# A change to a kernel

A Trainium2 kernel in Tile. Each change is traced through the code before it is run; then its result is given, and at the end why.

## The inputs

From the reference program:

~~~python
D_MODEL = 1024
BATCH = 1
SEQ = 1024
DEPTH = 2
N_A_LAYERS = DEPTH // 2
N_B_LAYERS = DEPTH - N_A_LAYERS
RET_HEADS = 4
RET_QK_DIM = 256
RET_V_DIM = 512
RET_WIDTH = RET_HEADS * RET_V_DIM
RET_QK_WIDTH = RET_HEADS * RET_QK_DIM
RET_CHUNK = 128
ROPE_BASE = 10000.0
SB_HEADS = 8
SB_QK_DIM = 128
SB_V_DIM = 256
SB_QK_WIDTH = SB_HEADS * SB_QK_DIM
SB_WIDTH = SB_HEADS * SB_V_DIM
SB_BLOCK = 128
EPS = 1e-6
kernel_name = "yoco_retention_stickbreaking_hybrid"
_drawn_inputs = setup_inputs
def setup_inputs(seed: int = 0) -> dict:
    key = jax.random.key(seed)
    ks = jax.random.split(key, 12)
    d = D_MODEL
    ret_in_cols = 2 * RET_QK_WIDTH + 2 * RET_WIDTH
    sb_in_cols = SB_QK_WIDTH + SB_WIDTH
    kv_cols = SB_QK_WIDTH + SB_WIDTH
    def gain(k, shape):
        return 1.0 + 0.02 * jax.random.normal(k, shape, jnp.float32)
    def dense(k, shape, fan_in):
        return jax.random.normal(k, shape, jnp.float32) * (fan_in ** -0.5)
    return {
        "x": jax.random.normal(ks[0], (BATCH, SEQ, d), jnp.float32),
        "ret_norm_pre": gain(ks[1], (N_A_LAYERS, d)),
        "ret_w_in": dense(ks[2], (N_A_LAYERS, d, ret_in_cols), d),
        "ret_w_out": dense(ks[3], (N_A_LAYERS, RET_WIDTH, d), RET_WIDTH),
        "ret_norm_post": gain(ks[4], (N_A_LAYERS, d)),
        "kv_norm": gain(ks[5], (d,)),
        "w_kv": dense(ks[6], (d, kv_cols), d),
        "sb_norm_pre": gain(ks[7], (N_B_LAYERS, d)),
        "sb_w_in": dense(ks[8], (N_B_LAYERS, d, sb_in_cols), d),
        "sb_w_out": dense(ks[9], (N_B_LAYERS, SB_WIDTH, d), SB_WIDTH),
        "sb_norm_post": gain(ks[10], (N_B_LAYERS, d)),
    }
def setup_inputs(seed=0):
    import zlib
    import numpy as np
    out = dict(_drawn_inputs(seed))
    spreads = {}
    factors = {'ret_norm_post': 3.309, 'kv_norm': 4.223, 'sb_norm_pre': 4.375, 'sb_norm_post': 5.052}
    for name, (base, spread) in spreads.items():
        noise = np.random.default_rng([zlib.crc32(name.encode()), seed]).standard_normal(out[name].shape)
        drawn = base * np.exp(spread * noise) if base else spread * noise
        out[name] = __import__('jax').numpy.asarray(drawn.astype(out[name].dtype))
    for name, factor in factors.items():
        out[name] = (out[name] * factor).astype(out[name].dtype)
    return out
~~~

## The kernel

This version passes the check below. Parts that the changes do not touch are left out, as marked.

~~~python
import math
from contextlib import ExitStack
import numpy as np
import concourse.bass as bass
import concourse.tile as tile
from concourse import mybir
from concourse._compat import with_exitstack
F32 = mybir.dt.float32
F32R = mybir.dt.float32r
AF = mybir.ActivationFunctionType
ALU = mybir.AluOpType
D = 1024
SEQ = 1024
HT = 512
NH = 4
QK = 256
VD = 512
NPAIR = 4
EPS = 1e-6
GAMMA = [math.exp(math.log1p(-(2.0 ** (-5.0 - h)))) for h in range(NH)]
SKEW = 2
LEAD = 2
QSCALE = 1.0 / math.sqrt(128.0)
G_PRE, G_POST, G_KV, G_SB, G_SBPOST = range(5)
@with_exitstack
def trunk(ctx, tc, xT, wts, gains, trig, ident_in, cols, out):
    nc = tc.nc
    sb = ctx.enter_context(tc.tile_pool(name="sb", bufs=1))
    ps = ctx.enter_context(tc.tile_pool(name="ps", bufs=1, space=bass.MemoryType.PSUM))
    dr = ctx.enter_context(tc.tile_pool(name="dr", bufs=1, space=bass.MemoryType.DRAM))
    BUFS = dict(xh=8, tab=2, wraw=6, whl=3, S=2, qk=1, v=4, vo=4, oT=1, A=5, sgn=2, AT=3,
                ko=2, sg=4, f2=6, acc=2, small=24, col=8, sc0=1, sc1=1, sc2=1, sc3=1, ma=2, mb=2, z=2, o=2)
    cnt = [0]
    def S(tag, shape, dt=F32):
        cnt[0] += 1
        return sb.tile([128] + list(shape), dt, tag=tag, name=f"{tag}{cnt[0]}", bufs=BUFS[tag])
    def PS(tag):
        cnt[0] += 1
        return ps.tile([128, 512], F32, tag=tag, name=f"p{tag}{cnt[0]}", bufs=BUFS[tag])
    def DRAM(name, dt):
        return dr.tile([128, 1024], dt, tag=name, name=name)
    def hl(tag):
        return S(tag, [2, 512], F32R)
    def f32(ap):
        return ap.bitcast(F32)
    def dma(dst, src, eng=nc.sync):
        eng.dma_start(dst.bitcast(F32), src.bitcast(F32))
    keep = tc.keep_in_program_order
    V, A_, G, MM = nc.vector, nc.scalar, nc.gpsimd, nc.tensor.matmul
    gn = sb.tile([128, 48], F32, name="gn")
    dma(gn[:, 0:40], gains)
    cc = sb.tile([128, 32], F32, name="cc")
    mhalf = sb.tile([128, 8], F32, name="mhalf")
    V.memset(mhalf[:], -0.5)
    warm = sb.tile([128, 8], F32, name="warm")
    A_.activation(warm[:], mhalf[:], AF.Sigmoid)
    ident = sb.tile([128, 128], F32, name="ident")
    identr = sb.tile([128, 128], F32R, name="identr")
    onesr = sb.tile([128, 128], F32R, name="onesr")
    ones = sb.tile([128, 128], F32, name="ones")
    V.memset(ones[:], 1.0)
    banks4 = ("ma", "ma", "mb", "mb")
    def late_constants():
        dma(ident[:], ident_in)
        dma(cc[:], cols)
        V.tensor_copy(identr[:], ident[:])
        V.tensor_copy(onesr[:], ones[:])
    def gcol(which, c):
        return gn[:, which * 8 + c:which * 8 + c + 1]
    def unit(idx, gain=None):
        w = S("whl", [2, 1024], F32R)
        for c in range(2):
            o = 512 * c
            raw = S("wraw", [512])
            dma(raw[:], wts[idx, :, o:o + 512])
            for a, b, g in [(p[0] - o, p[1] - o, p[2]) for p in gain if o <= p[0] < o + 512] if gain else [(0, 512, None)]:
                split((w[:, 0, o + a:o + b], w[:, 1, o + a:o + b]), raw[:, a:b], g)
        return w
    def mm3(p, lh, ll, rh, rl, start, stop, goes_on=False):
        kw = dict(skip_group_check=True) if goes_on else {}
        MM(p, lh, rh, start=start, stop=False, **kw)
        MM(p, lh, rl, start=False, stop=False, **kw)
        MM(p, ll, rh, start=False, stop=stop, **kw)
    class Chunks(list):
        def __init__(self, chunks, pre=None):
            super().__init__(chunks)
            self.pre = pre
        def __getitem__(self, i):
            x = super().__getitem__(i)
            return Chunks(x, None if i.start else self.pre) if isinstance(i, slice) else x
        def __add__(self, other):
            turn = self[-2]
            def both():
                other.pre()
                turn()
            return Chunks(list(self)[:-2] + [both, self[-1]] + list(other), self.pre)
    def ahead(n, make):
        box = {}
        def get(u):
            if u < n and u not in box:
                box[u] = make(u)
            return box.get(u)
        return get
    def proj(base, xh, typ, evac, gain=None):
        box = {}
        get = ahead(4, lambda kk: unit(base + kk, gain(kk) if gain else None))
        def chunk(j):
            kk, half, c = j // 4, j // 2 % 2, j % 2
            i = 2 * kk + c
            if j == 0:
                box["b"] = [PS(n) for n in banks4]
            w, x, banks = get(kk), xh[i], box["b"]
            if j % 4 == LEAD:
                get(kk + 1)
            for b in (2 * half, 2 * half + 1):
                bl = slice(128 * b, 128 * b + 128)
                if typ == "N":
                    n = slice(512 * c + 128 * b, 512 * c + 128 * b + 128)
                    mm3(banks[b][:], w[:, 0, n], w[:, 1, n], x[:, 0, :], x[:, 1, :], i == 0, i == 7)
                else:
                    n = slice(512 * c, 512 * c + 512)
                    mm3(banks[b][:], x[:, 0, bl], x[:, 1, bl], w[:, 0, n], w[:, 1, n], i == 0, i == 7)
            if j >= 12 and c:
                evac(2 * half, banks)
        return Chunks([lambda j=j: chunk(j) for j in range(16)], lambda: get(0))
    def outproj(base, oT, y_d, first, acc=None, tags=None):
        box = {}
        get = ahead(4, lambda ng: unit(base + ng))
        def sum_so_far(c):
            y = S("f2", [512])
            if not first:
                dma(y[:], y_d[c])
            return y
        sums = ahead(8, sum_so_far)
        def chunk(j):
            c, half = divmod(j, 2)
            ng, b = divmod(c, 2)
            w = get(ng)
            if j % 4 == LEAD:
                get(ng + 1)
            if half == 0:
                box["p"] = PS(tags[c % 4] if tags and c < 4 else banks4[c % 4])
                sums(c)
                if not first:
                    sums(c + 1)
                    sums(c + 2)
            p, y = box["p"], sums(c)
            for e in (2 * half, 2 * half + 1):
                n = slice(256 * e + 128 * b, 256 * e + 128 * b + 128)
                mm3(p[:], w[:, 0, n], w[:, 1, n], oT()[e][:, 0, :], oT()[e][:, 1, :], e == 0, e == 3)
            if half == 0:
                return
            if first:
                A_.activation(y[:], p[:], AF.Copy)
            else:
                V.tensor_tensor(y[:], p[:], y[:], ALU.add)
            dma(y_d[c], y[:])
            if acc is not None:
                sumsq(acc, y[:], c)
        return Chunks([lambda j=j: chunk(j) for j in range(16)], lambda: get(0))
    def merge(main, *sides, nxt=None):
        done = [0] * len(sides)
        for i, m in enumerate(main):
            if nxt and nxt.pre and i == len(main) - 2:
                nxt.pre()
            m()
            for k, (steps, lead, tail) in enumerate(sides):
                n = len(main) - lead - tail
                upto = min(len(steps), len(steps) * max(0, i + 1 - lead) // n)
                while done[k] < upto:
                    steps[done[k]]()
                    done[k] += 1
    def sumsq(acc, src, c):
        if c == 0:
            acc.append(S("acc", [512]))
            A_.activation(acc[0][:], src, AF.Square)
        else:
            t = S("f2", [512])
            A_.activation(t[:], src, AF.Square)
            G.tensor_tensor(acc[0][:], acc[0][:], t[:], ALU.add)
    def rstd_col(acc):
        p = PS("z")
        for b in range(4):
            MM(p[:, b:b + 1], acc[:, 128 * b:128 * b + 128], ones[:, 0:1], start=True, stop=True)
        ms = S("small", [4])
        V.tensor_scalar(ms[:], p[:, 0:4], 1.0 / D, EPS, ALU.mult, ALU.add)
        col = S("col", [4])
        G.tensor_tensor(col[:], ms[:], mhalf[:, 0:4], ALU.pow)
        return col
    def diag(col):
        d = hl("sgn")
        for b in range(4):
            n = slice(128 * b, 128 * b + 128)
            V.tensor_scalar(d[:, 0, n], ident[:], col[:, b:b + 1], None, ALU.mult)
            V.scalar_tensor_tensor(d[:, 1, n], ident[:], col[:, b:b + 1], f32(d[:, 0, n]), ALU.mult, ALU.subtract)
        return d
    def keep_row(d):
        p = PS("z")
        for l in range(2):
            MM(p[:], onesr[:], d[:, l, :], start=l == 0, stop=l == 1)
        row = S("acc", [512])
        A_.activation(row[:], p[:], AF.Copy)
        return row
    def split(dst, src, scale=None):
        if scale is None:
            A_.activation(dst[0], src, AF.Copy)
            V.tensor_tensor(dst[1], src, f32(dst[0]), ALU.subtract)
        else:
            A_.activation(dst[0], src, AF.Copy, scale=scale)
            V.scalar_tensor_tensor(dst[1], src, scale, f32(dst[0]), ALU.mult, ALU.subtract)
    def flat(x):
        return x[:, :, :].rearrange("p a b -> p (a b)")
    st_d = [[DRAM(f"st{h}{d}", F32R) for d in range(2)] for h in range(NH)]
    y_d = [[dr.tile([128, 512], F32, tag=f"y{t}{c}", name=f"y{t}{c}") for c in range(8)] for t in range(2)]
    h_d = [[DRAM(f"h{t}{c}", F32) for c in range(4)] for t in range(2)]
    k_d = [DRAM(f"k{h}", F32R) for h in range(8)]
    v_d = [[DRAM(f"v{p}{b}", F32R) for b in range(4)] for p in range(NPAIR)]
    class Ctx:
        pass
    xp = xT.rearrange("(c k p) t -> k p c t", c=2, k=4, p=128)
    def a_load(t, i, tag):
        raw = S(tag, [1024])
        dma(raw[:].rearrange("p (c t) -> p c t", c=2), xp[i][:, :, HT * t:HT * t + HT])
        return raw
    def a_prep(t):
        X = Ctx()
        X.xh, X.T, X.raw = [None] * 8, [None] * 4, [None] * 4
        X.cos, X.sin = S("tab", [512]), S("tab", [512])
        def tables():
            dma(X.cos[:], trig[0, :, HT * t:HT * t + HT])
            dma(X.sin[:], trig[1, :, HT * t:HT * t + HT])
        tags = ["A"] * 5 + ["AT"] * 3
        def norm(k):
            i, c = k % 4, k // 4
            if t and c == 0:
                X.raw[i] = a_load(t, i, "S")
                if i == 3:
                    tables()
            src = X.raw[i][:, 512 * c:512 * c + 512]
            V.scalar_tensor_tensor(src, src, gcol(G_PRE, k), X.row[:], ALU.mult, ALU.mult)
            x = X.xh[k] = hl("xh")
            split((x[:, 0, :], x[:, 1, :]), src)
        def sums(i):
            raw = X.raw[i]
            q = [raw[:, 256 * n:256 * n + 256] for n in range(4)]
            X.T[i] = []
            a, b = S("f2", [2, 256]), S("f2", [2, 256])
            V.tensor_tensor(a[:, 0], q[0], q[1], ALU.subtract)
            V.tensor_tensor(a[:, 1], q[2], a[:, 0], ALU.subtract)
            V.tensor_tensor(b[:, 0], q[2], q[0], ALU.subtract)
            V.tensor_tensor(b[:, 1], q[3], a[:, 1], ALU.subtract)
            for f in (a, b):
                x = S(tags.pop(0), [2, 2, 256], F32R)
                split((x[:, :, 0, :], x[:, :, 1, :]), f[:])
                X.T[i] += [x[:, 0], x[:, 1]]
        if t:
            return X, [f for i in range(4) for f in (lambda i=i: norm(i), lambda i=i: norm(4 + i), lambda i=i: sums(i))]
        first = Ctx()
        first.xh = [None] * 8
        def load(k):
            i, c = k % 4, k // 4
# ... lines 262 to 265 left out
            if k == 0:
                first.o = S("oT", [4, 2, 512], F32R)
            if k == 4:
                first.o = S("qk", [4, 2, 512], F32R)
            x = first.xh[k] = first.o[:, k % 4]
            split((x[:, 0, :], x[:, 1, :]), src, gcol(G_PRE, k))
            if k == 0:
                first.acc = S("acc", [512])
                A_.activation(first.acc[:], src, AF.Square)
            else:
                f = S("f2", [512])
                A_.activation(f[:], src, AF.Square)
                V.tensor_tensor(first.acc[:], first.acc[:], f[:], ALU.add)
        def stat1():
            tables()
            first.col = rstd_col(first.acc)
        def stat2():
            first.d = diag(first.col)
        def stat3():
            X.row = keep_row(first.d)
        return X, first, [lambda k=k: load(k) for k in range(8)], \
            [stat1, stat2, stat3] + [lambda k=k: norm(k) for k in range(8)], [lambda i=i: sums(i) for i in range(4)]
    def a_stats(t):
        box = {}
        def sq(i):
            for k in (2 * i - 2, 2 * i - 1):
                if k < 0:
                    continue
                raw = box[k]
                if k == 0:
                    box["acc"] = S("acc", [512])
                    A_.activation(box["acc"][:], raw[:], AF.Square)
                else:
                    A_.activation(raw[:], raw[:], AF.Square)
                    G.tensor_tensor(box["acc"][:], box["acc"][:], raw[:], ALU.add)
            for k in (2 * i, 2 * i + 1):
                if k < 8:
                    raw = box[k] = S("sg", [512])
                    dma(raw[:], xT[128 * k:128 * k + 128, HT * t:HT * t + HT])
        def col():
            box["col"] = rstd_col(box["acc"])
        def dia():
            box["d"] = diag(box["col"])
        def row():
            rowh[0] = keep_row(box["d"])
# ... lines 311 to 321 left out
    class AHead:
        def __init__(self, t, h, X):
            self.t, self.h, self.X, self.base = t, h, X, 16 * h
        def qk(self):
# ... lines 326 to 335 left out
        def vput(self, tb, src, c):
            x = self.v[tb] = hl("v")
            split((x[:, 0, :], x[:, 1, :]), src, c)
        def gput(self, tb, src):
            g = self.sg[tb] = S("sg", [512])
            A_.activation(g[:], src, AF.Sigmoid)
            V.tensor_tensor(g[:], src, g[:], ALU.mult)
        def first_v(self, X):
            self.v = [None] * 4
            def evac(n, bv):
                vc = S("small", [4])
                V.tensor_tensor(vc[:], X.col[:], cc[:, 4 * self.h:4 * self.h + 4], ALU.mult)
                for b in (n, n + 1):
                    self.vput(b, bv[b][:], vc[:, b:b + 1])
            return proj(self.base + 4, X.xh, "V", evac)
        def first_g(self):
            self.sg = [None] * 4
            def evac(n, bg):
                for b in (n, n + 1):
                    self.gput(b, bg[b][:])
            return proj(self.base + 8, self.X.xh, "V", evac)
        def vg(self):
            X, base, h = self.X, self.base, self.h
            self.v, self.sg = [None] * 4, [None] * 4
            box = {"S": [None, None]}
            def left(n, i):
                w = S("whl", [2, 1024], F32R)
                if n == 5:
# ... lines 364 to 366 left out
                    def load(which, kk):
                        raw = S("wraw", [512])
                        dma(raw[:], wts[base + 4 + 4 * which + kk, :, cl])
                        return raw[:]
# ... lines 371 to 390 left out
                return w
            def right(n, kt, tb):
                tl = slice(128 * tb, 128 * tb + 128)
                if n in (1, 2, 3):
                    x, o = X.xh[kt + (0 if n == 1 else 4)], 0 if n == 3 else 256
                    return [x[:, l, o + 128 * tb:o + 128 * tb + 128] for l in range(2)]
                return [X.T[kt][{5: 0, 6: 1, 7: 2, 4: 3}[n]][:, l, tl] for l in range(2)]
            def copy(p):
                c = S("f2", [512])
                A_.activation(c[:], p[:], AF.Copy)
                return c
            def plus(c, p):
                V.tensor_tensor(c[:], p[:], c[:], ALU.add)
                return c[:]
# ... lines 405 to 438 left out
            return Chunks([lambda n=n, i=i, kk=kk: chunk(n, i, kk) for n, i in order for kk in range(2)], lambda: get(0))
        def out(self, y_d, acc=None, tags=None):
            return outproj(self.base + 12, lambda: self.oT, y_d, self.h == 0, acc, tags)
        def scores(self):
# ... lines 443 to 481 left out
            def state_in():
                for d in range(2):
                    s = hl("ko")
                    dma(flat(s), st_d[h][d][:])
                    self.state.append(s)
# ... lines 487 to 508 left out
            def normed():
                ib, p, r, nb = late.pop(0)
                if ib % 2 == 0:
                    self.on2 = S("sgn", [1024])
                on = self.on2[:, 512 * (ib % 2):512 * (ib % 2) + 512]
                A_.activation(on, p[:], AF.Identity, scale=r[:], bias=nb[:])
                self.on.append(on)
# ... lines 516 to 521 left out
        def begin(self):
            steps = self.mix()
            self.left = steps[self.nmix:]
            return steps[:self.nmix]
        def rest(self):
            return self.left if self.nmix else self.mix()
        def tail(self):
            return self.rest() + self.gate(), 1, 4
        def gate(self):
            o = S("qk" if self.h == NH - 1 else "oT", [4, 2, 512], F32R)
            self.oT = [o[:, e] for e in range(4)]
            def step(ib):
                on = self.on[ib]
                V.tensor_tensor(on, on, self.sg[ib][:], ALU.mult)
                pt = PS("z")
                il = slice(128 * ib, 128 * ib + 128)
                for e in range(4):
                    nc.tensor.transpose(pt[:, 128 * e:128 * e + 128], on[:, 128 * e:128 * e + 128], ident[:])
                split((o[:, :, 0, il], o[:, :, 1, il]), pt[:].rearrange("p (e n) -> p e n", e=4))
            return [lambda ib=ib: step(ib) for ib in range(4)]
    def a_post(t, y_d, acc):
        box = {}
        def stat1():
            box["col"] = rstd_col(acc[0])
        def stat2():
            box["d"] = diag(box["col"])
        def row():
            box["rows"] = keep_row(box["d"])
            box["acc"] = S("acc", [512])
        def load(k):
            y, raw = box[k] = pair(k) if t else (S("vo", [512]), S("vo", [512]))
            dma(y[:], y_d[k])
            dma(raw[:], xT[128 * k:128 * k + 128, HT * t:HT * t + HT])
        def add(k):
            c2, c = divmod(k, 2)
            y, raw = box[k]
            V.scalar_tensor_tensor(y[:], y[:], gcol(G_POST, k), box["rows"][:], ALU.mult, ALU.mult)
            (V if t else G).tensor_tensor(y[:], y[:], raw[:], ALU.add)
            dma(h_d[t][c2][:, 512 * c:512 * c + 512], y[:])
        def square(k):
            y, raw = box[k]
            if k == 0:
                A_.activation(box["acc"][:], y[:], AF.Square)
            else:
                A_.activation(raw[:], y[:], AF.Square)
                G.tensor_tensor(box["acc"][:], box["acc"][:], raw[:], ALU.add)
        def stat3():
            colh[t] = rstd_col(box["acc"])
        return [stat1, stat2, row] + in_turn(8, 3 if t else 0, load, add, square) + [stat3]
    def in_turn(n, lead, load, add, square=None):
        def step(k):
            if k == 0:
                for i in range(lead):
# ... lines 575 to 583 left out
    def pair(k):
        if k % 3 == 2:
            return S("tab", [512]), S("tab", [512])
        x = S("S", [2, 512])
        return x[:, 0], x[:, 1]
    def c_prep(t):
        X = Ctx()
        X.xh = [None] * 8
        box = {}
        def load(k):
            c2, c = divmod(k, 2)
            if c == 0:
                raw = box["raw"] = S("A", [2, 512])
                dma(flat(raw), h_d[t][c2][:])
                V.tensor_tensor(raw[:], raw[:], rowh[0][:].unsqueeze(1).broadcast_to([128, 2, 512]), ALU.mult)
            x = X.xh[k] = hl("xh")
            split((x[:, 0, :], x[:, 1, :]), box["raw"][:, c])
        return X, [lambda k=k: load(k) for k in range(8)]
    def c_stats(t):
        box = {}
        def dia():
            box["d"] = diag(colh[t])
        def row():
            rowh[0] = keep_row(box["d"])
        return [dia, row]
    def gkq(kk):
        return [(512 * c + 256 * s, 512 * c + 256 * s + 256, gcol((G_KV, G_SB)[s], 2 * kk + c))
                for c in range(2) for s in range(2)]
    def gone(which):
        return lambda kk: [(512 * c, 512 * c + 512, gcol(which, 2 * kk + c)) for c in range(2)]
    class CPair:
        def __init__(self, t, pr, X):
            self.t, self.pr, self.X, self.base, self.off = t, pr, X, 64 + 16 * pr, HT * t
            self.oT = [None] * 4
            self.A = [[], []]
# ... lines 619 to 632 left out
            def evac(n, bv):
                for b in (n, n + 1):
                    x = S("v", [2, 2, 256], F32R)
                    pv = bv[b][:].rearrange("p (h e) -> p h e", h=2)
                    split((x[:, :, 0, :], x[:, :, 1, :]), pv)
                    self.v.append(x)
                    if self.t == 0:
                        dma(v_d[self.pr][b][:], x[:].rearrange("p h l e -> p (h l e)"))
            return proj(self.base + 4, self.X.xh, "V", evac, gone(G_KV))
        def gproj(self):
            self.sg = []
            def evac(n, bg):
                for b in (n, n + 1):
                    g = S("sg", [512])
                    A_.activation(g[:], bg[b][:], AF.Sigmoid)
                    V.tensor_tensor(g[:], bg[b][:], g[:], ALU.mult)
                    self.sg.append(g)
            return proj(self.base + 8, self.X.xh, "N", evac, gone(G_SB))
        def out(self, y_d, acc=None):
            return outproj(self.base + 12, lambda: self.oT, y_d, self.pr == 0, acc)
        def rows(self, hh):
            box = {}
            def row(tb, part):
# ... lines 656 to 660 left out
                W = off + w
# ... lines 662 to 678 left out
        def tail(self):
            self.gate0()
            st, gate = self.mix(1)
            return st + [gate], 3, 1
        def mix(self, hh):
# ... lines 684 to 686 left out
            box = {}
            def turn(i):
                own, s = blocks[i]
                t0 = s if own else 0
# ... lines 691 to 703 left out
            def mul(i):
# ... lines 705 to 709 left out
                for e in range(2):
                    el = slice(128 * e, 128 * e + 128)
                    mm3(box["po"][e][:, tl], vh[:, el], vl[:, el], at[i][:, 0, tl], at[i][:, 1, tl], i == 0, i == nb - 1)
            def step(i):
                if i < nb:
                    turn(i)
                if i >= SKEW:
                    mul(i - SKEW)
# ... lines 718 to 725 left out
            return [lambda i=i: step(i) for i in range(nb + SKEW)], gate
    def c_post(t, y_d, acc):
        box = {}
        def stat1():
            box["col"] = rstd_col(acc[0])
        def stat2():
            box["d"] = diag(box["col"])
        def row():
            box["rows"] = keep_row(box["d"])
        def load(k):
            c2, c = divmod(k, 2)
            y, raw = box[k] = pair(k)
            dma(y[:], y_d[k])
            dma(raw[:], h_d[t][c2][:, 512 * c:512 * c + 512])
        def add(k):
            y, raw = box[k]
            V.scalar_tensor_tensor(y[:], y[:], gcol(G_SBPOST, k), box["rows"][:], ALU.mult, ALU.mult)
            V.tensor_tensor(y[:], y[:], raw[:], ALU.add)
            dma(out[128 * k:128 * k + 128, HT * t:HT * t + HT], y[:])
        return [stat1, stat2, row] + in_turn(8, 2, load, add)
    def finish(t, P, y_d):
        w = [[None, None] for _ in range(4)]
        hs, y, acc, box = [], [], S("acc", [512]), {}
# ... lines 749 to 757 left out
        def fetch():
            f = S("oT", [8, 512])
            for c in range(8):
                dma(f[:, c], y_d[c])
                y.append(f[:, c])
# ... lines 763 to 788 left out
        def row(th):
            box["row"] = PS("z")
            MM(box["row"][:, :256], ones[:], box["d"][:, :256], start=True, stop=True)
        def write(th, k):
            tl = slice(256 * th, 256 * th + 256)
            h = hs[k // 2][:, 512 * (k % 2) + 256 * th:512 * (k % 2) + 256 * th + 256]
            V.scalar_tensor_tensor(y[k][:, tl], y[k][:, tl], gcol(G_SBPOST, k), box["row"][:, :256], ALU.mult, ALU.mult)
            (G if th == 0 or k in (0, 2, 4) else V).tensor_tensor(y[k][:, tl], y[k][:, tl], h, ALU.add)
            dma(out[128 * k:128 * k + 128, HT * t + 256 * th:HT * t + 256 * th + 256], y[k][:, tl])
        def post(th):
            return [lambda: col(th), lambda: row(th)] + [lambda k=k: write(th, k) for k in range(8)]
# ... lines 800 to 802 left out
    def run():
        phases = [("A", 0), ("A", 1), ("C", 0), ("C", 1)]
        X, first, load, norm, sums = a_prep(0)
        post, pend = [], []
        def go(main, sides=None):
            if pend:
                m, s = pend.pop()
                merge(m, *(s() if s else []), nxt=main)
            if main is not None:
                pend.append((main, sides))
        for ip, (kind, t) in enumerate(phases):
            yd, last = y_d[ip % 2], None
            nxt = phases[ip + 1] if ip + 1 < len(phases) else None
            n0, n1, n2 = 4, 5, 2
            post3 = [post[:n0], post[n0:n0 + n1], post[n0 + n1:n0 + n1 + n2], post[n0 + n1 + n2:]]
# ... lines 818 to 820 left out
            for u in range(4):
                if kind == "A":
                    H = AHead(t, u, X)
                    if u == 0 and ip == 0:
                        main = H.first_v(first)
                        load[0]()
                        for k in range(8):
# ... lines 828 to 833 left out
                            if k > 2:
                                norm[k - 3]()
                        go(H.qk(), lambda: [(norm[5:], 0, 4)])
                        go(H.first_g(), lambda H=H: [(H.scores(), 6, 0), (sums, 0, 6)])
                        H.nmix = 0
                        last = H
                        continue
                    elif u == 0:
                        go(H.qk())
                    else:
                        n = 7 if ip == 0 and u == 1 else 8
                        go(H.qk(), lambda L=last, n=n: [(L.rest(), 0, n), (L.gate(), 18 - n, 2)])
                        held = last.out(yd, None, None if u < 3 else ("ma",) * 4)
                        go(held if u < 3 else held[:4],
                           lambda H=H, L=last, u=u, side=(pre if u == 2 and nxt[0] == "A" else post[:5] if u == 1 else post[7:10] if u == 2 else pre, 0, 2 if u < 3 else 0):
                           [(L.give, 0, 12 if u < 3 else 0), side, (H.scores(), 5, 1) if u < 3 else ([], 0, 0)])
                        held = held[4:]
                    H.nmix = 3 if t else 2
                    go(H.vg(), lambda H=H, u=u, more=post[5:7] if u == 1 else post[10:] if u == 2 else []:
                       [([], 0, 0) if 0 < u < 3 else (H.scores(), 3, 15), (H.begin(), 20, 0), (more, 4, 8)])
                    last = H
                else:
                    P = CPair(t, u, X)
                    if u == 0:
                        go(P.kqproj())
                        go(P.vproj(), lambda P=P: [(P.rows(0), 2, 0), (post3[0], 5, 0)])
                    else:
                        def ends(L=last, more=post3[2] if u == 1 else []):
                            L.gate0()
                            st, gate = L.mix(1)
                            return [(st + [gate], 6, 2), (more, 0, 4)]
                        go(P.kqproj(), ends)
                        held = last.out(yd)
                        if u < 3:
                            go(held + P.vproj(), lambda P=P, more=(post3[3], 4, 0) if u == 1 else (pre, 8, 8): [(P.rows(0), 4, 8), more])
                        else:
                            go(P.vproj(), lambda P=P: [(P.rows(0), 4, 4)])
                    def weigh(P=P, u=u):
                        st, gate = P.mix(0)
                        P.gate0 = gate
                        return [(st + P.rows(1), 5 if u == 0 else 0, 0), (post3[1] if u == 0 else [], 2, 0)]
                    go(P.gproj(), weigh)
                    last = P
            acc = []
            if nxt:
                go(held, lambda L=last: [L.tail(), (load[:n], 0, 0)])
                X, load = (a_prep if nxt[0] == "A" else c_prep)(nxt[1])
                X.row = rowh[0]
                n = len(load) // 2
                go(last.out(yd, acc), lambda L=last, load=load, n=n: [(L.give if kind == "A" else [], 0, 12), (load[n:], 0, 4)])
                post = (a_post if kind == "A" else c_post)(t, yd, acc)
            else:
                go(None)
                prep, fetch, (first, second), post = finish(t, last, yd)
                merge(held, last.tail(), (prep, 0, 0))
                fetch()
                merge(first)
                merge(second, (post(0), 1, 1))
                for s in post(1):
                    s()
    with tc.manual_schedule(engines={mybir.EngineType.DVE}):
        run()
def _shape_constants():
    half = QK // 2
    inv = (np.float32(1.0) / (np.float32(10000.0) ** (np.arange(half, dtype=np.float32) / np.float32(half)))).astype(np.float32)
    ang = (np.arange(SEQ, dtype=np.float32)[None, :] * inv[:, None]).astype(np.float32)
    trig = np.stack([np.cos(ang.astype(np.float64)), np.sin(ang.astype(np.float64))]).astype(np.float32)
    cols = np.zeros((128, 32), np.float64)
    p = np.arange(128, dtype=np.float64)
    for h in range(NH):
        for b in range(4):
            lg = math.log1p(-(2.0 ** (-5.0 - h)))
            t = 128 * b + p
            cols[:, 4 * h + b] = np.exp(-lg * t)
            cols[:, 16 + 4 * h + b] = EPS * 256.0 * np.exp(-2.0 * lg * t)
    return trig, np.eye(128, dtype=np.float32), cols.astype(np.float32)
def _in_units(w):
    return w.reshape(4, 2, 128, 512).transpose(0, 2, 1, 3).reshape(4, 128, 1024)
def _out_units(w):
    return w.reshape(4, 128, 4, 256).transpose(2, 1, 0, 3).reshape(4, 128, 1024)
def kernel(x, ret_norm_pre, ret_w_in, ret_w_out, ret_norm_post, kv_norm, w_kv,
           sb_norm_pre, sb_w_in, sb_w_out, sb_norm_post):
    import concourse.bacc as bacc
    from concourse.bass_utils import run_bass_kernel_spmd
    x = np.asarray(x)
    wi, wo = np.asarray(ret_w_in)[0], np.asarray(ret_w_out)[0]
    wk, si, so = np.asarray(w_kv), np.asarray(sb_w_in)[0], np.asarray(sb_w_out)[0]
    units = []
    for h in range(NH):
        a, b = 256 * h, 512 * h
        units += [_in_units(np.concatenate([wi[:, a:a + 256], wi[:, 1024 + a:1280 + a]], axis=1)),
                  _in_units(wi[:, 2048 + b:2560 + b]), _in_units(wi[:, 4096 + b:4608 + b]),
                  _out_units(wo[b:b + 512])]
    for p in range(NPAIR):
        a, b = 256 * p, 512 * p
        units += [_in_units(np.concatenate([wk[:, a:a + 256], si[:, a:a + 256]], axis=1)),
                  _in_units(wk[:, 1024 + b:1536 + b]), _in_units(si[:, 1024 + b:1536 + b]),
                  _out_units(so[b:b + 512])]
    gains = np.stack([np.asarray(g).reshape(8, 128) for g in
                      (ret_norm_pre, ret_norm_post, kv_norm, sb_norm_pre, sb_norm_post)])
    trig, ident, cols = _shape_constants()
    ins = {
        "xT": np.ascontiguousarray(x[0].T),
        "wts": np.ascontiguousarray(np.concatenate(units)),
        "gains": np.ascontiguousarray(gains.transpose(2, 0, 1).reshape(128, 40)),
        "trig": trig,
        "ident": ident,
        "cols": cols,
    }
    nc = bacc.Bacc("TRN2", target_bir_lowering=False, num_devices=1, dynamic_dma_scratch_size=1024)
    arrays, args = {}, []
    for name, a in ins.items():
        arrays[f"in_{name}_dram"] = a
        args.append(nc.dram_tensor(f"in_{name}_dram", a.shape, mybir.dt.from_np(a.dtype), kind="ExternalInput").ap())
    args.append(nc.dram_tensor("out_0_dram", (D, SEQ), F32, kind="ExternalOutput").ap())
    with tile.TileContext(nc) as tc:
        trunk(tc, *args)
    r = run_bass_kernel_spmd(nc, [arrays], core_ids=[0])
    return np.ascontiguousarray(r.results[0]["out_0_dram"].T)[None]
~~~

## The check

Each version is built for the chip and then run in the instruction-level simulator with its race detector on. The run must end, and the outputs must be finite and agree with the reference within bounds. A version can fail by a data race, a semaphore race, a deadlock, NaN or inf, wrong values, a read of memory that it has not written, or a refusal by the build. The simulator fills memory that was never written with NaN and refuses most reads of bytes that still belong to an earlier tile. Tile gives a tile its slot at its first write; tiles of one tag take their slots in the order in which the code first writes them, while other ready work may be reordered; a deadlock over slots is found when the kernel is built.

## Change 1, to the kernel above

~~~diff
--- before.py
+++ after.py
@@ -22,9 +22,343 @@
 LEAD = 2
 QSCALE = 1.0 / math.sqrt(128.0)
 G_PRE, G_POST, G_KV, G_SB, G_SBPOST = range(5)
+PEE, ACTE, DVEE, POOLE, SPE = range(5)
+ENGINES = ("tensor", "scalar", "vector", "gpsimd", "sync")
+LAG = {(PEE, ACTE): 37, (PEE, DVEE): 38, (PEE, SPE): 31, (PEE, POOLE): 60,
+       (ACTE, PEE): 53, (ACTE, DVEE): 33, (ACTE, POOLE): 68, (ACTE, SPE): 26,
+       (DVEE, PEE): 55, (DVEE, ACTE): 34, (DVEE, POOLE): 79, (DVEE, SPE): 28,
+       (POOLE, PEE): 55, (POOLE, ACTE): 33, (POOLE, DVEE): 34, (POOLE, SPE): 27,
+       (SPE, PEE): 40, (SPE, ACTE): 23, (SPE, DVEE): 24, (SPE, POOLE): 73}
+OVERLAP = (0, 100, 80, 45, 0)
+DMA_SPARE = 300.0
+class Tile:
+    def __init__(self, pool, shape, dt, name, tag=None, bufs=None, psum=False, dram=False):
+        self.pool, self.shape, self.dt, self.name, self.tag, self.bufs = pool, list(shape), dt, name, tag, bufs
+        self.psum, self.dram = psum, dram
+        self.real, self.log, self.users, self.left = None, [], 0, 0
+        self.at = None
+        n = math.prod(self.shape[1:])
+        self.grain = 64 if n > 64 else 1
+        self.view = View(self, (), np.arange(n, dtype=np.int32).reshape([1] + self.shape[1:]))
+    def ap(self):
+        if self.real is None:
+            kw = dict(tag=self.tag, bufs=self.bufs) if self.bufs else {}
+            self.real = self.pool.tile(self.shape, self.dt, name=self.name, **kw)
+        return self.real
+class View:
+    def __init__(self, tile, chain, cells):
+        self.tile, self.chain, self.cells = tile, chain, cells
+    def _to(self, step, cells):
+        return View(self.tile, self.chain + (step,), cells)
+    def __getitem__(self, k):
+        ks = k if isinstance(k, tuple) else (k,)
+        return self._to(("__getitem__", (k,), {}), self.cells[(slice(None),) + ks[1:]])
+    def bitcast(self, dt):
+        return self._to(("bitcast", (dt,), {}), self.cells)
+    def unsqueeze(self, n):
+        return self._to(("unsqueeze", (n,), {}), np.expand_dims(self.cells, n))
+    def broadcast_to(self, shape):
+        return self._to(("broadcast_to", (shape,), {}), self.cells)
+    def rearrange(self, how, **kw):
+        left, right = how.split("->")
+        a, b = _groups(left), _groups(right)
+        sizes = dict(kw)
+        x = self.cells
+        for g, n in zip(a, x.shape):
+            known = math.prod(sizes[v] for v in g if v in sizes and v != "p")
+            free = [v for v in g if v not in sizes]
+            if free:
+                sizes[free[0]] = n // known
+        names = [v for g in a for v in g]
+        x = x.reshape([sizes[v] for v in names])
+        x = x.transpose([names.index(v) for g in b for v in g])
+        x = x.reshape([math.prod(sizes[v] for v in g) for g in b])
+        return self._to(("rearrange", (how,), kw), x)
+    def mask(self):
+        t = self.tile
+        if t.psum:
+            return 1
+        m = 0
+        for c in np.unique(self.cells // t.grain):
+            m |= 1 << int(c)
+        return m
+    def size(self):
+        return self.cells.size
+    def ap(self):
+        x = self.tile.ap()
+        for name, a, kw in self.chain:
+            x = x[a[0]] if name == "__getitem__" else getattr(x, name)(*a, **kw)
+        return x
+def _groups(t):
+    out, inner = [], None
+    for w in t.replace("(", " ( ").replace(")", " ) ").split():
+        if w == "(":
+            inner = []
+        elif w == ")":
+            out.append(inner)
+            inner = None
+        elif inner is not None:
+            inner.append(w)
+        else:
+            out.append([w])
+    return out
+def _real(x):
+    return x.ap() if isinstance(x, View) else x
+class Op:
+    pass
+class Recorder:
+    def __init__(self, nc):
+        self.nc, self.ops, self.last_weights = nc, [], None
+        for e, name in enumerate(ENGINES):
+            setattr(self, name, Engine(self, e, name))
+    def tile(self, pool, shape, dt, name, **kw):
+        return Tile(pool, shape, dt, name, **kw).view
+    def add(self, engine, method, args, kw):
+        o = Op()
+        o.i, o.engine, o.method, o.args, o.kw = len(self.ops), engine, method, args, kw
+        views = [x for x in list(args) + list(kw.values()) if isinstance(x, View)]
+        out = args[0]
+        o.deps, o.tiles = set(), []
+        for x in views:
+            if x.tile not in o.tiles:
+                o.tiles.append(x.tile)
+        for x in views:
+            t, m, w = x.tile, x.mask(), x is out
+            for j, jm, jw in t.log:
+                if jm & m and (w or jw):
+                    o.deps.add(j)
+        for x in views:
+            t, m, w = x.tile, x.mask(), x is out
+            if w:
+                t.log = [(j, jm & ~m, jw) for j, jm, jw in t.log if jm & ~m]
+            t.log.append((o.i, m, w))
+        o.deps.discard(o.i)
+        self.cost(o, out, [x for x in views if x is not out])
+        for t in o.tiles:
+            t.users += 1
+        self.ops.append(o)
+    def cost(self, o, out, ins):
+        e, m, kw = o.engine, o.method, o.kw
+        n = out.size() if isinstance(out, View) else ins[0].size()
+        psum = any(x.tile.psum for x in ins)
+        small = sum(1 for x in ins[1:] if x.size() <= 4 < n)
+        o.port, o.step = False, 0
+        if e == SPE:
+            o.bytes, o.store = n * 512, not isinstance(out, View) or out.tile.dram
+            o.took = 385
+            return
+        if e == PEE:
+            fp = ins[0].tile.dt == F32 and m == "transpose"
+            w = (id(ins[0].tile), ins[0].chain) if m == "matmul" else (id(ins[0].tile), 0)
+            key = (ins[0].tile.name, int(ins[0].cells.flat[0]))
+            new, self.last_weights = key != self.last_weights, key
+            if m == "transpose":
+                pace = 109 if fp else 62
+            elif ins[0].tile.dt == F32:
+                pace = 224 if n == 1 else 1.6 * n
+            else:
+                pace = n * 0.4434 if n >= 256 else max(n * 0.4434, 112 if new else 57)
+            o.step, o.took = pace, pace + 162
+            return
+        if e == ACTE:
+            base = 171 + 0.833 * n if psum else 212 + 0.805 * n
+            o.took = base + (80 if small == 1 else 180 if small else 0)
+        elif e == DVEE:
+            if m == "tensor_tensor_scan":
+                o.took, o.port = 225 + 2.0 * n, True
+            elif m in ("tensor_tensor", "scalar_tensor_tensor"):
+                two = sum(1 for x in ins if x.size() > 4) > 1
+                o.port = two and not psum
+                o.took = (208 if m[0] == "s" and not psum else 147) + 1.046 * n
+            elif m == "bn_stats":
+                o.took = 692
+            else:
+                o.took = 140 + 1.05 * n
+        else:
+            o.port = True
+            if m == "affine_select":
+                o.took = 180 + 0.89 * n
+            elif kw.get("op") == ALU.pow or ALU.pow in o.args:
+                o.took = 390 + 160 * n
+            else:
+                o.took = 186 + 2.16 * n
+        o.step = o.took - OVERLAP[e]
+    def emit(self, order):
+        for o in order:
+            f = getattr(getattr(self.nc, ENGINES[o.engine]), o.method)
+            f(*[_real(a) for a in o.args], **{k: _real(v) for k, v in o.kw.items()})
+class Engine:
+    def __init__(self, rec, e, name):
+        self._rec, self._e, self._name = rec, e, name
+    def __getattr__(self, method):
+        return lambda *a, **kw: self._rec.add(self._e, method, a, kw)
+class Plan:
+    def __init__(self, ops):
+        self.ops = ops
+        n = len(ops)
+        self.succ = [[] for _ in ops]
+        for o in ops:
+            for j in o.deps:
+                self.succ[j].append(o.i)
+        users, self.turn = {}, {}
+        for o in ops:
+            o.gets, o.puts = [], []
+            for t in o.tiles:
+                if t.bufs:
+                    if t not in users:
+                        users[t] = []
+                        o.gets.append(t)
+                        self.turn.setdefault(t.tag, []).append(t)
+                    users[t].append(o.i)
+        self.users = users
+        self.reuse = [[] for _ in ops]
+        for seq in self.turn.values():
+            for k in range(seq[0].bufs, len(seq)):
+                first = users[seq[k]][0]
+                ends = sorted((users[t] for t in seq[:k]), key=lambda u: u[-1])
+                for j in ends[k - seq[0].bufs]:
+                    if j < first:
+                        self.reuse[j].append(first)
+        for tag, seq in self.turn.items():
+            marks = sorted([(users[t][0], 1) for t in seq] + [(users[t][-1] + 0.5, -1) for t in seq])
+            live = 0
+            for at, d in marks:
+                live += d
+                if live > seq[0].bufs and d > 0: print('over', tag, live, at, ops[int(at)].method, [t.name for t in ops[int(at)].tiles], {t.name: (users[t][0], users[t][-1]) for t in seq if users[t][0] <= at <= users[t][-1]})
+    def limits(self, when, end):
+        late = [0.0] * len(self.ops)
+        for o in reversed(self.ops):
+            x = when[o.i] if o.engine == PEE else end
+            took = 2800 if o.engine == SPE else o.took
+            for j in self.succ[o.i]:
+                x = min(x, late[j] - took - 40)
+            for j in self.reuse[o.i]:
+                x = min(x, late[j] - took - 40)
+            late[o.i] = x
+        return late
+    def run(self, late, look=True):
+        ops = self.ops
+        n = len(ops)
+        need = [len(o.deps) for o in ops]
+        ready = [0.0] * n
+        end = [0.0] * n
+        start = [0.0] * n
+        waiting = [[] for _ in ENGINES]
+        pe = [o.i for o in ops if o.engine == PEE]
+        at_pe = 0
+        free = [0.0] * 5
+        port = {DVEE: 0.0, POOLE: 0.0}
+        server = 0.0
+        slots = {tag: [0.0] * seq[0].bufs for tag, seq in self.turn.items()}
+        next_turn = {tag: 0 for tag in self.turn}
+        left = {t: len(u) for t, u in self.users.items()}
+        last = dict.fromkeys(self.users, 0.0)
+        for o in ops:
+            if not need[o.i] and o.engine != PEE:
+                waiting[o.engine].append(o.i)
+        order = []
+        def possible(i):
+            o = ops[i]
+            r = ready[i]
+            for t in o.gets:
+                s = slots[t.tag]
+                if not s or self.turn[t.tag][next_turn[t.tag]] is not t:
+                    return None
+                m = min(s) + 35
+                if m > r:
+                    r = m
+            return r
+        def best(e):
+            if e == PEE:
+                if at_pe == len(pe) or need[pe[at_pe]]:
+                    return None
+                r = possible(pe[at_pe])
+                return None if r is None else (max(r, free[e]), pe[at_pe])
+            c = []
+            for i in waiting[e]:
+                r = possible(i)
+                if r is not None:
+                    c.append((max(r, free[e]), late[i], i))
+            if not c:
+                return None
+            t0 = min(c)[0]
+            t, l, i = min((x for x in c if x[0] <= t0 + 30), key=lambda x: (x[1], x[2]))
+            if look:
+                step = 385 if e == SPE else ops[i].step
+                for x in c:
+                    if t < x[0] < t + step and x[1] < l and x[1] < t + step:
+                        if l > x[0] + (385 if e == SPE else ops[x[2]].step):
+                            t, l, i = x
+                            step = 385 if e == SPE else ops[i].step
+            return t, i
+        while len(order) < n:
+            pick = None
+            for e in range(5):
+                b = best(e)
+                if b and (pick is None or b < pick):
+                    pick = b
+            assert pick, "nothing can go on"
+            t, i = pick
+            o = ops[i]
+            e = o.engine
+            if e == SPE:
+                server = max(t + 1200, server) + o.bytes / 300.0
+                end[i] = server + (217 if o.store else 717) + DMA_SPARE
+                free[e] = t + 385
+            else:
+                took = o.took
+                if o.port:
+                    other = POOLE if e == DVEE else DVEE
+                    if port[other] > t:
+                        took += port[other] - t
+                    port[e] = t + took - 60
+                end[i] = t + took
+                free[e] = t + (o.step if e == PEE else took - OVERLAP[e])
+            start[i] = t
+            order.append(i)
+            if e == PEE:
+                at_pe += 1
+            else:
+                waiting[e].remove(i)
+            for tl in o.gets:
+                s = slots[tl.tag]
+                s.remove(min(s))
+                next_turn[tl.tag] += 1
+            for tl in o.tiles:
+                if tl.bufs:
+                    left[tl] -= 1
+                    last[tl] = max(last[tl], end[i])
+                    if not left[tl]:
+                        slots[tl.tag].append(last[tl])
+            for j in self.succ[i]:
+                need[j] -= 1
+                ready[j] = max(ready[j], end[i] + (LAG[e, ops[j].engine] if e != ops[j].engine else 20 if e == SPE else 0))
+                if not need[j] and ops[j].engine != PEE:
+                    waiting[ops[j].engine].append(j)
+        return order, start, end
+    def best(self, rounds=3):
+        ops = self.ops
+        when, t = [0.0] * len(ops), 6000.0
+        for o in ops:
+            if o.engine == PEE:
+                when[o.i] = t
+                t += o.step
+        found = None
+        for _ in range(rounds):
+            late = self.limits(when, t + 9000.0)
+            order, start, end = self.run(late)
+            if found is None or max(end) < found[0]:
+                found = (max(end), order, start)
+            for o in ops:
+                if o.engine == PEE:
+                    when[o.i] = start[o.i]
+                    t = start[o.i]
+            print('sched', max(end), 'last pe', t)
+        return found
 @with_exitstack
 def trunk(ctx, tc, xT, wts, gains, trig, ident_in, cols, out):
-    nc = tc.nc
+    rec = Recorder(tc.nc)
+    nc = rec
     sb = ctx.enter_context(tc.tile_pool(name="sb", bufs=1))
     ps = ctx.enter_context(tc.tile_pool(name="ps", bufs=1, space=bass.MemoryType.PSUM))
     dr = ctx.enter_context(tc.tile_pool(name="dr", bufs=1, space=bass.MemoryType.DRAM))
@@ -33,31 +367,30 @@
     cnt = [0]
     def S(tag, shape, dt=F32):
         cnt[0] += 1
-        return sb.tile([128] + list(shape), dt, tag=tag, name=f"{tag}{cnt[0]}", bufs=BUFS[tag])
+        return rec.tile(sb, [128] + list(shape), dt, f"{tag}{cnt[0]}", tag=tag, bufs=BUFS[tag])
     def PS(tag):
         cnt[0] += 1
-        return ps.tile([128, 512], F32, tag=tag, name=f"p{tag}{cnt[0]}", bufs=BUFS[tag])
+        return rec.tile(ps, [128, 512], F32, f"p{tag}{cnt[0]}", tag=tag, bufs=BUFS[tag], psum=True)
     def DRAM(name, dt):
-        return dr.tile([128, 1024], dt, tag=name, name=name)
+        return rec.tile(dr, [128, 1024], dt, name, dram=True)
     def hl(tag):
         return S(tag, [2, 512], F32R)
     def f32(ap):
         return ap.bitcast(F32)
     def dma(dst, src, eng=nc.sync):
         eng.dma_start(dst.bitcast(F32), src.bitcast(F32))
-    keep = tc.keep_in_program_order
     V, A_, G, MM = nc.vector, nc.scalar, nc.gpsimd, nc.tensor.matmul
-    gn = sb.tile([128, 48], F32, name="gn")
+    gn = rec.tile(sb, [128, 48], F32, "gn")
     dma(gn[:, 0:40], gains)
-    cc = sb.tile([128, 32], F32, name="cc")
-    mhalf = sb.tile([128, 8], F32, name="mhalf")
+    cc = rec.tile(sb, [128, 32], F32, "cc")
+    mhalf = rec.tile(sb, [128, 8], F32, "mhalf")
     V.memset(mhalf[:], -0.5)
-    warm = sb.tile([128, 8], F32, name="warm")
+    warm = rec.tile(sb, [128, 8], F32, "warm")
     A_.activation(warm[:], mhalf[:], AF.Sigmoid)
-    ident = sb.tile([128, 128], F32, name="ident")
-    identr = sb.tile([128, 128], F32R, name="identr")
-    onesr = sb.tile([128, 128], F32R, name="onesr")
-    ones = sb.tile([128, 128], F32, name="ones")
+    ident = rec.tile(sb, [128, 128], F32, "ident")
+    identr = rec.tile(sb, [128, 128], F32R, "identr")
+    onesr = rec.tile(sb, [128, 128], F32R, "onesr")
+    ones = rec.tile(sb, [128, 128], F32, "ones")
     V.memset(ones[:], 1.0)
     banks4 = ("ma", "ma", "mb", "mb")
     def late_constants():
@@ -211,7 +544,7 @@
     def flat(x):
         return x[:, :, :].rearrange("p a b -> p (a b)")
     st_d = [[DRAM(f"st{h}{d}", F32R) for d in range(2)] for h in range(NH)]
-    y_d = [[dr.tile([128, 512], F32, tag=f"y{t}{c}", name=f"y{t}{c}") for c in range(8)] for t in range(2)]
+    y_d = [[rec.tile(dr, [128, 512], F32, f"y{t}{c}", dram=True) for c in range(8)] for t in range(2)]
     h_d = [[DRAM(f"h{t}{c}", F32) for c in range(4)] for t in range(2)]
     k_d = [DRAM(f"k{h}", F32R) for h in range(8)]
     v_d = [[DRAM(f"v{p}{b}", F32R) for b in range(4)] for p in range(NPAIR)]
@@ -891,8 +1224,10 @@
                 merge(second, (post(0), 1, 1))
                 for s in post(1):
                     s()
-    with tc.manual_schedule(engines={mybir.EngineType.DVE}):
-        run()
+    run()
+    end, order, start = Plan(rec.ops).best()
+    with tc.manual_schedule():
+        rec.emit([rec.ops[i] for i in order])
 def _shape_constants():
     half = QK // 2
     inv = (np.float32(1.0) / (np.float32(10000.0) ** (np.arange(half, dtype=np.float32) / np.float32(half)))).astype(np.float32)
~~~

### Trace

1. The diff, hunk by hunk.
- Hunk 1 adds `Tile`, `View`, `Recorder`, `Engine` and `Plan`. Instructions are recorded with `deps` from cell masks, ordered by a list scheduler, then emitted. No semaphore is written by hand.
- Hunk 1, end: `nc` becomes `rec`, so `V`, `A_`, `G`, `MM` and `dma` record instead of issuing.
- Hunk 2: `S`, `PS`, `DRAM` and the constants `gn`, `cc`, `mhalf`, `warm`, `ident`, `identr`, `onesr`, `ones` become lazy tiles. `keep` is removed. `BUFS` is unchanged. `DRAM` loses `tag=name`.
- Hunk 3: `y_d` becomes lazy and loses its tags.
- Hunk 4: `run()` records, `Plan.best()` orders, and `rec.emit` issues under `tc.manual_schedule()` with no `engines` argument.

2. Removed items. No printed line uses `keep`; the left-out parts cannot be checked for it, and the diff touches none of them. The old block `manual_schedule(engines={DVE})` carried no explicit wait. Tile still derives every semaphore from the accesses it sees, now in emitted order. An edge missing from `deps` therefore shows as a read traced before its write, or as a different value read, not as an unordered pair.

3. Untagged tiles. `Tile.ap` passes `kw = {}` when `bufs` is None. Do 16 `y` tiles, 8 `st`, 8 `h`, 8 `k` and 16 `v` tiles fall under one tag of the `bufs=1` pool `dr`? The default tag follows the name, and each call passes a distinct one: `f"y{t}{c}"`, `f"st{h}{d}"`, `f"h{t}{c}"`, `f"k{h}"`, `f"v{p}{b}"`. The constants keep the same `name=` they had. `if self.real is None` allocates once per tile. No two long-lived tiles carry one name. Space is the same as before, since shapes and `bufs` are copied through.

4. Masks. For `hl("xh")`, n = 1024, `grain` 64, 16 bits. `x[:, 0, :]` is cells 0 to 511, bits 0 to 7; `x[:, 1, :]` is bits 8 to 15. In `split`, the ScalarE copy writes bits 0 to 7, and the VectorE subtract reads them through `f32(dst[0])`, whose `bitcast` keeps `cells`, so `jm & m and (w or jw)` gives the edge. `gn` has n = 48, grain 1: the DMA writes bits 0 to 39, and `gcol(G_SBPOST, 7)` reads cell 39. `col` has n = 4, grain 1. A PSUM tile has mask 1, so every access to a bank is ordered against the last write.

5. Does the pruning `jm & ~m` lose an edge? A write first collects edges from all overlapping entries, then replaces them, so later accesses depend on it and through it on the earlier ones. With grain 64 a partial write of a cell still chains this way. Partition indices are dropped by `ks[1:]`, which only adds edges. In place, `V.tensor_tensor(y[:], p[:], y[:], ALU.add)` has two distinct views of `y`; `out` logs a write, the later view logs a read of the same bits, and both entries are this op. In `norm`, `src` is passed twice as one object, both count as `w`, and a write depends on all earlier readers and writers. The chain holds in each form.

6. Second outputs. `out = args[0]` is the only view marked as written. Any output passed by keyword would be logged as a read, and its consumer would get no edge from it. The printed calls, `scale=scale`, `scale=r[:]`, `bias=nb[:]`, pass only inputs by keyword. The bodies of `mix`, `rows`, `scores` and `turn` are partly left out, so whether one of them uses a keyword output is not visible. `cost` names `tensor_tensor_scan`, `bn_stats` and `affine_select`, and has no case for an accumulator.

7. `rearrange`. `flat` uses `"p a b -> p (a b)"` on cells of shape [1, 2, 512]: `p` is not in `sizes`, gets 1 // 1 = 1, then a = 2, b = 512, result [1, 1024]. `"p (c t) -> p c t", c=2` on [1, 1024]: known 2, t = 512. `"p (e n) -> p e n", e=4` on 512 gives n = 128. `"p h l e -> p (h l e)"` gives 1024 cells. `broadcast_to` leaves cells at [1, 1, 512], and in `c_prep` it is passed directly without further indexing. `xp = xT.rearrange(...)` acts on a real access pattern. All shapes resolve.

8. `cost`. For the final store `dma(out[...], y[:])`, `args[0]` is real, n comes from `ins[0].size()`, and no view is marked written; `out` is never read back and the regions are disjoint. For `V.memset`, `ins` is empty and the last branch uses only n. For `rstd_col`, `ALU.pow in o.args` compares views by identity, then finds the enum. `LAG` holds all 20 ordered pairs of different engines. DMAs map to `SPE` through the default `eng=nc.sync`, now `rec.sync`. No printed call raises here.

9. PSUM groups. `at_pe` walks `pe` in recorded order, so the `mm3` chains and their `start` flags keep their sequence. In `outproj`, c = 0: half 0 issues e = 0, 1 with `start` at e = 0, half 1 issues e = 2, 3, then the copy reads `p` and depends on the last matmul, which replaced mask 1. At c = 7, tag `mb`, the same holds. Two readers of one bank on ScalarE and VectorE, as in `split` from `pt`, get no edge from the PSUM mask but are ordered through `dst[0]`, and Tile serialises same-bank pairs of two engines. The Trainium skill, "PSUM — Partial Sum Buffer", warns that even two reads collide; that guard stays with Tile.

10. Slots in the emitted order. `possible` returns None unless `turn[tag][next_turn]` is the tile and a slot is free. A slot returns only when `left[tl]` reaches 0, that is after every user of the old tile is already in `order`. So in the emitted list each first use follows all uses of a released tile of its tag. For `wraw`, 6 slots: tile 7 is written only after a `split` pair of an earlier one is listed. Executed serially, the list never exceeds `bufs`, and fixed per-engine orders taken from one such list cannot form a cycle.

11. Can `Plan.run` stop at `assert pick`? If the recorded order stays within `bufs`, take the earliest unscheduled op. Its deps are earlier, hence done. Its tile's turn has come, since turns follow recorded first use. Later tiles of that tag cannot have taken slots before it. Tiles holding slots are earlier ones with users left, all live at that point of the recorded order, so fewer than `bufs`. It is always possible.

12. If the recorded order exceeds `bufs` somewhere, the case the `'over'` print reports, progress needs the releasing op to move ahead of the allocating one. The old schedule fixed only VectorE and let other engines reorder; `Plan` frees four engines and fixes TensorE. A stall needs a PSUM tag whose release waits on a later matmul. For `z`, 2 slots: `rstd_col`, `keep_row` and `gate` each consume `p` in the same step. `proj` takes two `ma` and two `mb` at j = 0, after the previous `evac` at j = 13 and 15. `finish`, `vg` and `mix` are partly left out, so their live counts cannot be formed.

13. One op getting two tiles of one tag would fail the turn test on the second. `load` in `a_post` allocates two `vo` tiles, but separate DMAs first touch them.

14. Weighing. No printed line yields a certain fault. Possible ones, in order met: an exception or stall while recording or planning left-out code, then an unmarked second output read too early. The riskiest new access is the first write to a reused slot after reordering, closed by `if not left[tl]: slots[tl.tag].append(last[tl])` with the turn test. The arithmetic per element is unchanged, so the version should pass.

Verdict before the run: it passes the check (chance of passing: 66 in 100).

### Result

The version deadlocked.

~~~text
DeadlockException: Deadlock detected!
Tile S1561_140 (needed by I-141, InstDMACopy from kernel.py::189) is waiting for a slot of tag 'S' of pool 'sb' (bufs=2); all of that tag's slots are held by S13_81, S3_77.
If the tiles on a line above must be live at the same time, raise bufs= for their tag or give some of them another tag.
  line 1284, in kernel: with tile.TileContext(nc) as tc:
~~~

## Trying a fix

The message says the DMA I-141 needs S1561_140 while S13_81 and S3_77 hold both slots of tag 'S'. In `Plan.__init__` only a tile's first recorded user receives `o.gets`; `possible` tests neither turn nor slot for any other user. `Recorder.add` links users only through overlapping cells. Unless `k % 3 == 2`, `pair(k)` puts `y` and `raw` in one 'S' tile. In `a_post(1)` the `y` DMA is recorded first and waits for `y_d`; the `raw` DMA fills other cells from `xT` and has no dependency. Hence it is emitted near the start, without the slot test; S1561 is likely such a tile. The change's `o.gets` scheme sets this off, against step 10's claim. Every later user of a buffered tile must follow its first one. An edge in `add` covers every tile written in parts.

~~~diff
--- before.py
+++ after.py
@@ -137,4 +137,8 @@
         for t in o.tiles:
             t.users += 1
+            if t.at is None:
+                t.at = o.i
+            elif t.bufs:
+                o.deps.add(t.at)
         self.ops.append(o)
     def cost(self, o, out, ins):
~~~

With the edge, the op that passed the turn and slot tests is emitted before every other user of its tile, so a first write follows the last use of the tile whose slot it takes. Edges point backwards in recorded order, so no cycle arises, and space is unchanged. Recording and planning already ran to the end. What remains is a stall in the stricter plan, or an unmarked output in left-out code that this deadlock hid; both seem less likely than a pass. Chance of passing: 77 in 100.

The patched version passed the check.

The pass confirms that no slot request comes too early; the patched version was not run on a chip. "Every later user of a buffered tile must follow its first one" is too strong: whichever user is emitted first need only pass the turn and slot test. The edge therefore gives up free choice among disjoint first writers, such as `fetch`'s eight DMAs, and the planner also waits for the first one's modelled end. That S1561 comes from `pair` remains a guess.

## Why change 1 failed

The rule comes from the check: Tile gives a tile its slot at its first write in emitted order, whichever instruction makes that write. A planner that reorders must therefore apply its slot test to the user that it emits first, which need not be the one recorded first.

In the passing kernel the tag's first writes were issued in program order, which Tile kept, so a later tile's partial write could not ask for a slot ahead of its turn.

On a chip. The build stops while the instructions are being ordered, so no program exists and nothing reaches a chip.

The trace in hindsight. Step 10 went wrong: "So in the emitted list each first use follows all uses of a released tile of its tag." It assumed that the first recorded user is also the first emitted one, which nothing enforced for a second writer of disjoint cells. "The list never exceeds `bufs`" is therefore false, and with it falls the support for "cannot form a cycle". Step 14 chose that same access as the riskiest and called it closed; its "No printed line yields a certain fault" is wrong too, since the faulty lines are printed in the diff.

Step 13 quoted only the `vo` arm of `load` in `a_post` and skipped `pair(k) if t`, where each of k = 0, 1, 3, 4, 6, 7 has one `S` tile that two DMAs write in disjoint halves. Step 2 listed the effects of a missing edge and left out the one met here, a slot request that comes too early.

The planner stall of step 12 was met in neither run. Its sentence "A stall needs a PSUM tag whose release waits on a later matmul" is false: with `TensorE` fixed to the recorded order, an SBUF tag that exceeds its `bufs` can stall too, when a matmul needs a new tile of the tag and only a later matmul frees the slot. The unmarked second output of step 6 could not show in the first run, which stopped before any value was computed. The patched version passed with `out = args[0]` unchanged, so no such output spoiled its values.

To carry over. When a change reorders instructions with its own model of pool slots, list every pooled tile that is written in disjoint parts by separate instructions. Check that each such writer, not only the first recorded one, is held until the tile has a slot.
